# A change to a kernel

A Trainium2 kernel in raw Bass. Each change is traced through the code before it is run; then its result is given, and at the end why.

## The inputs

From the reference program:

~~~python
D_MODEL = 1024
BATCH = 1
SEQ = 256
DEPTH = 1
PLE_DIM = 256
MIX_WIDTH = D_MODEL
HG_WIDTH = D_MODEL // 2
HG_HEADS = 4
HG_DK = HG_WIDTH // HG_HEADS
HG_DV = HG_WIDTH // HG_HEADS
HG_CHUNK = 64
SB_WIDTH = MIX_WIDTH - HG_WIDTH
SB_HEADS = 8
SB_DH = SB_WIDTH // SB_HEADS
SB_BLOCK = 128
D_FF = -(-8 * D_MODEL // (3 * 256)) * 256
IN_COLS = 4 * HG_WIDTH + 3 * SB_WIDTH
EPS = 1e-6
D_MIX = D_MODEL
D_LRU = D_MIX // 2
LRU_HEADS = 8
LRU_HEAD_DIM = D_LRU // LRU_HEADS
CONV_WIDTH = 4
LRU_C = 8.0
D_GLA = D_MIX - D_LRU
GLA_HEADS = 4
GLA_DV = D_GLA // GLA_HEADS
GLA_DK = GLA_DV // 2
GLA_GATE_RANK = 16
GLA_GATE_NORM = 16.0
GLA_CHUNK = 64
N_GROUPS = 4
EXPERTS_PER_GROUP = 8
N_EXPERTS = N_GROUPS * EXPERTS_PER_GROUP
TOP_K = 2
D_EXPERT = D_MODEL // 2
MOE_BLOCK = 256
D_IN_PROJ = 2 * D_LRU + 2 * GLA_HEADS * GLA_DK + 2 * D_GLA + GLA_GATE_RANK
_drawn_inputs = setup_inputs
def setup_inputs(seed=0):
    out = dict(first_inputs(seed))
    for name, value in second_inputs(seed + 1).items():
        if name != "x":
            out[name + "_2"] = value
    return out
def setup_inputs(seed=0):
    import zlib
    import numpy as np
    out = dict(_drawn_inputs(seed))
    spreads = {}
    factors = {'conv_b_2': 3.393,
     'lru_br_2': 23.312,
     'lru_bi_2': 7.56,
     'gla_ba_2': 8.0,
     'b_coarse_2': 28.581,
     'b_fine_2': 8.0}
    for name, (base, spread) in spreads.items():
        noise = np.random.default_rng([zlib.crc32(name.encode()), seed]).standard_normal(out[name].shape)
        drawn = base * np.exp(spread * noise) if base else spread * noise
        out[name] = __import__('jax').numpy.asarray(drawn.astype(out[name].dtype))
    for name, factor in factors.items():
        out[name] = (out[name] * factor).astype(out[name].dtype)
    return out
~~~

## The kernel

This version passes the check below. Parts that the changes do not touch are left out, as marked.

~~~python
from contextlib import ExitStack
import concourse.bass as bass
from concourse import mybir
F32 = mybir.dt.float32
F32R = mybir.dt.float32r
I32 = mybir.dt.int32
U32 = mybir.dt.uint32
ALU = mybir.AluOpType
ACT = mybir.ActivationFunctionType
AX = mybir.AxisListType
P = 128
EPS = 1e-6
SQRT_2_OVER_PI = 0.7978845608028654
GELU_CUBIC = 0.044715
NEG_BIG = -1.0e30
def build_program(nc, d, out):
    T, D = d["x"].shape[1:]
    KT = D // P
    TT = T // P
# ... lines 20 to 23 left out
    HW = d["hg_out_norm"].shape[1]
    HT = HW // P
    HG_HEADS = HT
    SB_DH = 64
    SB_HEADS = HW // SB_DH
    SCALE_SB = float(SB_DH) ** -0.5
    GLA_HEADS, GLA_DK = 4, 64
    GLA_QT = GLA_HEADS * GLA_DK // P
    GLA_CHUNK = 64
# ... lines 33 to 43 left out
    CH = 2048
    assert (T, D, DE, NE) == (256, 1024, 512, 32) and HW == 512
    ctx = ExitStack()
    with ctx:
        def sb(name, shape, dt=F32):
            return ctx.enter_context(nc.sbuf_tensor(name, shape, dt))
        shared, outs = {}, 0
        for n, (norm, tiles) in enumerate((("n1", KT), ("nhg", HT), ("nsb", HT), ("npost", KT),
                                           ("nffn", KT), ("nfpost", KT), ("nmix2", KT),
                                           ("nffn2", KT))):
            for part in ("ss", "rms", "rinv"):
                shared[f"{norm}_{part}"] = (f"norm_{part}", n)
# ... lines 56 to 69 left out
        for n, layer in enumerate(("proj1", "wout1", "ffn", "pgate", "proj2", "wout2")):
            for part in ("hi", "lo"):
                shared[f"{layer}_src_{part}"] = (f"src_{part}", 4 * n)
# ... lines 73 to 76 left out
            for name in names:
                shared.setdefault(name, (name, 1))
# ... lines 79 to 86 stand in the diff
                           ("lru_root", 1), ("gout_ready", 1), ("og_out", 2), ("og_sq", 2),
# ... lines 88 to 94 stand in the diff
                           ("b64_ready", 8), ("b256_ready", 2), ("la_ready", 4), ("gi_ready", 1),
                           ("gelu_a", 2), ("gelu_in", 1), ("a2_ready", 1), ("lru_m", 1),
                           ("gelu_y", 1), ("u_ready", 1), ("lru_h", 4), ("og_rinv", 2),
# ... lines 98 to 104 stand in the diff
                          ("ohg_done", 2), ("osb_done", 2), ("y_done", 1), ("pp_done", 4))),
                ("pe_b", (("glr_done", 1), ("gv_done", 2), ("ga_done", 1), ("lgate_done", 2),
# ... lines 107 to 114 left out
        def sem(name):
            name, _ = shared.get(name, (name, 0))
            if name not in sems:
                sems[name] = ctx.enter_context(nc.semaphore(name))
            return sems[name]
        def with_float32r(name, shape):
            at = -(-nc.sbuf_base // 32) * 32
            plain = sb(name, shape)
            return plain, nc.alloc_sbuf_tensor_at(name + "_r", shape, F32R, offset=at)
        Wlo, Wlo_r = with_float32r("Wlo", [P, 6 * CH])
        Whi, Whi_r = with_float32r("Whi", [P, 6 * CH])
        slot = [Wlo[:, i * CH:(i + 1) * CH] for i in range(6)]
        slot += [Whi[:, i * CH:(i + 1) * CH] for i in range(6)]
        slot_r = [Wlo_r[:, i * CH:(i + 1) * CH] for i in range(6)]
        slot_r += [Whi_r[:, i * CH:(i + 1) * CH] for i in range(6)]
        projR = sb("projR", [P, (IN1 // P) * T])
        R24, R24_r = with_float32r("R24", [P, 3 * KT * T])
        hT = sb("hT", [P, KT * T])
        mixin = sb("mixin", [P, KT * T])
        G4 = sb("G4", [P, HT * T])
        T4, T4_r = with_float32r("T4", [P, HT * T])
        V4 = sb("V4", [P, TT * HW])
        SV4 = sb("SV4", [P, TT * HW])
        S4 = sb("S4", [P, HT * T])
        SX2 = sb("SX2", [P, HT * P])
        rms = sb("rms", [P, HT * T])
        uT = R24[:, 0:KT * T]
        sq = R24[:, KT * T:2 * KT * T]
        xk = R24[:, 2 * KT * T:3 * KT * T]
# ... lines 144 to 158 stand in the diff
        brow = sb("brow", [P, P])
        vec = sb("vec", [P, P])
        badaT = sb("badaT", [P, 6 * KT])
        modT = sb("modT", [P, 6 * KT])
        small = sb("small", [P, 64])
# ... lines 164 to 175 left out
        bank = [ctx.enter_context(nc.psum_tensor(f"bank{i}", [P, 512], F32)) for i in range(8)]
        def tile(region, k, n=1):
            return region[:, k * T:(k + n) * T]
        def half(region, k, t):
            return region[:, k * T + t * P:k * T + (t + 1) * P]
# ... lines 181 to 191 left out
        def upto(name, value=1):
            _, before = shared.get(name, (name, 0))
            return sem(name), value + before
# ... lines 195 to 256 left out
        def act_source(act, name, src, at, ready):
            for b in range(4):
                ready(b)
                act.activation(tile(R24_r[:, at[0]:at[0] + KT * T], 2 * b, 2), tile(src, 2 * b, 2),
                               ACT.Copy).then_inc(sem(f"{name}_src_hi"), 1)
        def dve_source(dve, name, src, at):
            for b in range(4):
                dve.wait_ge(*upto(f"{name}_src_hi", b + 1))
                dve.tensor_tensor(tile(R24_r[:, at[1]:at[1] + KT * T], 2 * b, 2),
                                  tile(src, 2 * b, 2),
                                  tile(R24_r[:, at[0]:at[0] + KT * T], 2 * b, 2).bitcast(F32),
                                  ALU.subtract).then_inc(sem(f"{name}_src_lo"), 1)
# ... lines 269 to 289 left out
        def act_norm(act, name, src, n, width, ready, layer=None):
# ... lines 291 to 298 left out
            act.activation(rms_of(name), bank[7][:, 0:T], ACT.Sqrt, bias=epsc[:, :],
                           scale=1.0 / width).then_inc(sem(f"{name}_rms"), 1)
# ... lines 301 to 333 left out
        gfin = rms
        gs = sb("gs", [P, 2 * KT])
        lru = sb("lru", [P, 4 * HT])
# ... lines 337 to 341 left out
        tbl = sb("tbl", [1, 2 * NE], I32)
# ... lines 343 to 345 left out
        xsT = projR[:, 0:KT * PADDED].rearrange("p (k s) -> p k s", k=KT)
# ... lines 347 to 351 left out
        PwT = G4[:, :].rearrange("p (c t) -> p c t", t=T)
        xw = [S4[:, 0:KT * WIN], S4[:, KT * WIN:2 * KT * WIN]]
        sil, hid = V4[2 * WIN:P, 0:256], V4[2 * WIN:P, 256:512]
        hidw = V4[:, 256:512]
        hidT, yb = SV4[:, 0:P], SV4[:, P:P + 256]
# ... lines 357 to 368 stand in the diff
            return mixin[:, b * 512:(b + 1) * 512]
        block = ctx.enter_context(nc.Block())
# ... lines 371 to 374 left out
        ADA_B = 6 * D // CH
# ... lines 376 to 379 left out
        def _(sp):
# ... lines 381 to 393 left out
            with sp.Fori(0, (KT - 2) // 2) as i:
                for par in range(2):
                    r = i * 2 + (1 + par)
                    for j in range(2):
                        sp.wait_ge(*upto(f"proj1_lo{j}", r * 2))
                        sp_load(sp, proj1, r, j)
                        for b in ADA_AFTER[j]:
                            sp.wait_ge(*upto(f"ada_done{b}", r))
                            ada_load(r + 1, par, b)
            for b in range(2):
                sp.wait_ge(*upto(f"ada_done{b}", KT))
# ... lines 405 to 431 left out
            for b in range(ADA_B):
                sp.wait_ge(*upto(f"ada_done{b}", KT))
# ... lines 434 to 489 left out
            sp.wait_ge(*upto("stored", 16 * TT))
        @block.gpsimd
# ... lines 492 to 518 stand in the diff
                pool.memset(second, 1.0).then_inc(sem("c1"), 1)
                pool.wait_ge(*upto("c1", n + 1))
                pool.affine_select(out=second, in_=second, compare_op=ALU.is_ge, fill=0.0, base=0,
                                   pattern=[[-2 * L, P // (2 * L)], [0, L]], channel_multiplier=1
                                   ).then_inc(sem("c1"), 1)
                pool.wait_ge(*upto("c1", n + 2))
                pool.affine_select(out=second, in_=second, compare_op=ALU.is_ge, fill=0.0, base=L - 1,
                                   pattern=[[2 * L, P // (2 * L)], [0, L]], channel_multiplier=-1
                                   ).then_inc(sem("c1"), 1)
                n += 3
            ch = lmask[:, CHUNK, :].rearrange("p (n l) -> p n l", l=GLA_CHUNK)
            pool.memset(ch, 1.0).then_inc(sem("c1"), 1)
            pool.wait_ge(*upto("c1", n + 1))
            pool.affine_select(out=ch, in_=ch, compare_op=ALU.is_ge, fill=0.0, base=0,
                               pattern=[[GLA_CHUNK, P // GLA_CHUNK], [1, GLA_CHUNK]],
                               channel_multiplier=-1).then_inc(sem("c1"), 1)
            pool.wait_ge(*upto("c1", n + 2))
            pool.affine_select(out=ch, in_=ch, compare_op=ALU.is_ge, fill=0.0, base=0,
                               pattern=[[-GLA_CHUNK, P // GLA_CHUNK], [0, GLA_CHUNK]],
                               channel_multiplier=1).then_inc(sem("c1"), 1)
            pool.affine_select(out=lmask[:, DIAG, :], in_=lmask[:, DIAG, :],
                               compare_op=ALU.not_equal, fill=1.0, base=0, pattern=[[-1, P]],
                               channel_multiplier=1).then_inc(sem("c1"), 1)
            pool.wait_ge(*upto("crep_ready", KT))
            with pool.Fori(0, KT - 1) as i:
                pool.wait_ge(*upto("ada_done2", i + 1))
                pool.tensor_copy(cnow, crep[:, bass.ds(i * 32 + 32, 32)]
# ... lines 546 to 553 stand in the diff
            pool.memset(wrb[:, :], 0.0).then_inc(sem("bd_zero"), 1)
            pool.memset(wib[:, :], 0.0).then_inc(sem("bd_zero"), 1)
            pool.wait_ge(*upto("vT_done"))
            pool.iota(iot[:, :], pattern=[[1, SLOTS]], base=0, channel_multiplier=0,
                      allow_small_or_imprecise_dtypes=True).then_inc(sem("iotas"), 1)
            pool.iota(iotg[:, :], pattern=[[0, TT], [1, NE]], base=0, channel_multiplier=0,
# ... lines 560 to 585 stand in the diff
                    pool.wait_ge(*upto(part, tiles * (b + 1)))
                    pool.tensor_tensor(tile(hT, 2 * b, 2), tile(hT, 2 * b, 2), tile(mixT, 2 * b, 2),
                                       ALU.add).then_inc(sem(name), 1)
# ... lines 589 to 627 left out
        def _(act):
# ... lines 629 to 642 left out
            act.wait_ge(*upto("c0", 7))
            act_norm(act, "n1", hT, KT, D, lambda b: act.wait_ge(*upto("hT_ready", b + 1)))
            act.wait_ge(*upto("vT_done"))
            act.activation(vec[:, 0:NV], bank[4][:, 0:NV], ACT.Copy).then_inc(sem("vec_ready"), 1)
            act.activation(badaT[:, :], bank[4][:, P:P + 6 * KT], ACT.Copy
                           ).then_inc(sem("vec_ready"), 1)
            act.activation(pT[:, :], bank[5][:, :], ACT.Copy).then_inc(sem("pT_ready"), 1)
            act.wait_ge(*upto("lbd_ready"))
            act.activation(small[:, 4:8], small[:, 0:4], ACT.Sigmoid).then_inc(sem("lb_ready"), 1)
            act.activation(small[:, 8:12], small[:, 0:4], ACT.Sigmoid, scale=-1.0
                           ).then_inc(sem("lb_ready"), 1)
            act.wait_ge(*upto("vec_ready", 2))
            act.activation(small[:, 16:24], vec[:, VO["c_2"]:VO["c_2"] + KT], ACT.Sigmoid
                           ).then_inc(sem("csig_ready"), 1)
            act_first(act, proj1)
            act_source(act, "proj1", uT, SRC_HI, lambda b: act.wait_ge(*upto("n1_out", 2 * b + 2)))
            act_dense(act, proj1, projR)
            act.wait_ge(*upto("proj1_out0", IN1 // 512))
            act.wait_ge(*upto("proj1_out1", IN1 // 512))
            act.activation(T4[:, :], tile(projR, 4, 4), ACT.Sigmoid).then_inc(sem("hg_sig"), 1)
            act.activation(S4[:, :], tile(projR, 0, 4), ACT.Sigmoid).then_inc(sem("hg_sig"), 1)
            act.wait_ge(*upto("f_ready", 4))
# ... lines 665 to 696 stand in the diff
                act.wait_ge(*upto("sx_ready", h + 1))
                act.activation(zb[:, h * 384:(h + 1) * 384], zb[:, h * 384:(h + 1) * 384], ACT.Exp
                               ).then_inc(sem("a_ready"), 1)
            for b in range(2):
                act.wait_ge(*upto("ohg_done", b + 1))
                act.activation(tile(mixin, 2 * b, 2), bank[b][:, :], ACT.Copy
                               ).then_inc(sem("ohg_out"), 1)
            act_norm(act, "nhg", mixin, HT, HW, lambda b: act.wait_ge(*upto("ohg_out", b + 1)))
            for b in range(2):
                act.wait_ge(*upto("osb_done", b + 1))
                act.activation(tile(mixin, HT + 2 * b, 2), bank[2 + b][:, :], ACT.Copy
# ... lines 708 to 722 left out
            act.activation(slot_r[6], slot[0], ACT.Copy).then_inc(sem("gate_hi"), 1)
            act.wait_ge(*upto("up_full", 16))
            act.activation(slot_r[8], slot[1], ACT.Copy).then_inc(sem("up_hi"), 1)
            act_norm(act, "nffn", hT, KT, D, lambda b: act.wait_ge(*upto("h1_ready", b + 1)))
            act.wait_ge(*upto("wout1_out1", 2))
            act_source(act, "ffn", uT, SRC_HI, lambda b: act.wait_ge(*upto("nffn_out", 2 * b + 2)))
            def ffn_parts(i, last):
# ... lines 730 to 732 left out
                if not last:
                    act.wait_ge(*upto("gate_full", i * 16 + 32))
                    act.activation(slot_r[6], slot[0], ACT.Copy).then_inc(sem("gate_hi"), 1)
                act.wait_ge(*upto("down_full", i * 16 + 16))
                act.wait_ge(*upto("down_done", i))
                act.activation(slot_r[10], slot[4], ACT.Copy).then_inc(sem("down_hi"), 1)
                act.wait_ge(*upto("hid_ready", i + 1))
                act.activation(T4_r[:, 0:512], S4[:, 512:1024], ACT.Copy).then_inc(sem("hid_hi"), 1)
                if not last:
                    act.wait_ge(*upto("up_full", i * 16 + 32))
                    act.wait_ge(*upto("up_done", i + 1))
                    act.activation(slot_r[8], slot[1], ACT.Copy).then_inc(sem("up_hi"), 1)
# ... lines 745 to 760 left out
            act.activation(lru[:, 0:HT], lam, ACT.Abs).then_inc(sem("lam"), 1)
            act.wait_ge(*upto("lam", 1))
            act.activation(lru[:, 0:HT], lru[:, 0:HT], ACT.Exp, scale=-1.0).then_inc(sem("lam"), 1)
            act.wait_ge(*upto("lam", 2))
            act.activation(lru[:, 0:HT], lru[:, 0:HT], ACT.Ln, bias=1.0).then_inc(sem("lam"), 1)
            act_dense(act, pgate, mixT, ACT.Sigmoid)
            def shift(name, mod_tile):
                for k in range(KT):
                    act.wait_ge(*upto(f"{name}_out", k + 1))
                    act.activation(tile(uT, k), tile(uT, k), ACT.Identity,
                                   bias=modT[:, mod_tile + k:mod_tile + k + 1]
# ... lines 772 to 779 left out
            act.activation(glr[:, :], bank[4][0:GATE_RANK, 0:T], ACT.Copy).then_inc(sem("glr_out"), 1)
# ... lines 781 to 787 left out
            for k in range(GLA_QT):
                act.activation(lsx[:, k * T:(k + 1) * T], bank[4][:, k * T:(k + 1) * T], ACT.Identity,
                               bias=v("gla_ba_2", k)).then_inc(sem("ga"), 1)
            act.wait_ge(*upto("ga", 2))
            act.activation(lsx[:, 512:1024], lsx[:, 0:512], ACT.Abs).then_inc(sem("ga"), 1)
# ... lines 793 to 800 left out
            act.activation(e2[0], b64, ACT.Exp, scale=IG).then_inc(sem("ge_ready"), 1)
            act.activation(e2[1], b64, ACT.Exp, scale=-IG).then_inc(sem("ge_ready"), 1)
            for n in range(2):
                act.wait_ge(*upto("gd_ready", 2 * n + 2))
                act.activation(e2[n], e2[n], ACT.Exp, scale=IG).then_inc(sem("ge_ready"), 1)
            for n, (b0, dst, bias) in enumerate(((0, T4, "lru_br_2"), (2, G4, "lru_bi_2"))):
                act.wait_ge(*upto("lgate_done", n + 1))
                for k in range(HT):
                    act.activation(tile(dst, k), bank[b0 + k // 2][:, (k % 2) * T:(k % 2 + 1) * T],
                                   ACT.Sigmoid, bias=v(bias, k)).then_inc(sem("lgate_out"), 1)
            act.wait_ge(*upto("la_ready", HT))
            act.activation(A8, T4[:, :], ACT.Exp).then_inc(sem("lru_a"), 1)
            act.activation(th, T4[:, :], ACT.Tanh, scale=-1.0).then_inc(sem("lru_th"), 1)
            act.wait_ge(*upto("gelu_in"))
            act.activation(gel, gel, ACT.Tanh, scale=SQRT_2_OVER_PI).then_inc(sem("gelu_tanh"), 1)
# ... lines 816 to 819 left out
            for b in range(2):
# ... lines 821 to 823 left out
                act.activation(tile(XC, 2 * b, 2), bank[b][:, :], ACT.Copy).then_inc(sem("og_out"), 1)
# ... lines 825 to 829 left out
            for b in range(2):
                act.wait_ge(*upto("og_ss", b + 1))
                act.activation(rms[:, b * 512:(b + 1) * 512], bank[2 + b][:, :], ACT.Sqrt,
                               bias=epsc[:, :], scale=1.0 / P).then_inc(sem("og_rms"), 1)
# ... lines 834 to 839 left out
            act.activation(lgT, bank[0][0:NL, 0:T], ACT.Copy).then_inc(sem("lgt_out"), 1)
            act.wait_ge(*upto("cs_ready"))
            act.activation(rt[:, 0:TT * NG], rt[:, 0:TT * NG], ACT.Exp).then_inc(sem("ec_ready"), 1)
# ... lines 843 to 847 left out
            act.activation(rs[:, 8:8 + TT], rs[:, 8:8 + TT], ACT.Exp).then_inc(sem("e21_ready"), 1)
# ... lines 849 to 861 left out
            def window(par, name, count):
# ... lines 863 to 870 left out
                act.activation(yb, bank[4 + par][:, 0:256], ACT.Copy).then_inc(sem(f"{name}y_out{par}"), 1)
# ... lines 872 to 900 left out
            for t in range(TT):
# ... lines 902 to 905 left out
                act.activation(rs[:, 22 + t:23 + t], rs[:, 20 + t:21 + t], ACT.Sqrt, bias=epsc[:, :],
                               scale=1.0 / D).then_inc(sem("fin_rms"), 1)
        @block.tensor
        def _(pe):
# ... lines 910 to 929 left out
            def ada(n, par, b, c, first, last):
# ... lines 931 to 935 left out
                mm.then_inc(sem(f"ada_done{b}"), 1)
# ... lines 937 to 958 left out
            for n, first in enumerate((8, 24)):
                for t in range(TT):
                    if n:
                        pe.wait_ge(*upto("vtok_ready", t + 1))
                    for c in range(4):
                        mm = pe.transpose(bank[2 + t][:, c * P:(c + 1) * P],
                                          half(projR, first + c, t), ident[:, :])
                    mm.then_inc(sem("vtok_done"), 1)
            pe.wait_ge(*upto("vtok_ready", 2 * TT))
            for h in range(SB_HEADS):
                if h >= 4:
                    pe.wait_ge(*upto("z_out", h - 3))
                r = slice((h % 2) * 64, (h % 2) * 64 + 64)
                q, k = tile(projR, 16 + h // 2)[r, :], tile(projR, 20 + h // 2)[r, :]
                pe.matmul(bank[h % 4][:, 0:256], k[:, 0:P], q[:, 0:T], start=True, stop=True)
# ... lines 974 to 983 stand in the diff
                        if L == P and t:
# ... lines 985 to 1020 stand in the diff
            for h in range(HG_HEADS):
                o = bank[h // 2][:, (h % 2) * T:(h % 2 + 1) * T]
                v0, v1 = (V4[:, t * HW + h * P:t * HW + (h + 1) * P] for t in range(TT))
                pe.matmul(o[:, 0:P], v0, half(S4, h, 0), start=True, stop=True)
                pe.matmul(o[:, P:T], v0, SX2[:, h * P:(h + 1) * P], start=True, stop=False)
                mm = pe.matmul(o[:, P:T], v1, half(S4, h, 1), start=False, stop=True)
                if h % 2:
                    mm.then_inc(sem("ohg_done"), 1)
            for h in range(SB_HEADS):
                pe.wait_ge(*upto("a_ready", h + 1))
                a = zb[:, h * 384:(h + 1) * 384]
# ... lines 1032 to 1121 left out
            for n, L in enumerate((0, 64, P)):
# ... lines 1123 to 1125 left out
                for h in range(GLA_HEADS):
                    r = slice((h % 2) * 64, (h % 2) * 64 + 64)
                    for t in range(TT):
                        if L == P and t:
                            continue
                        kt, qt = (0, 1) if L == P else (t, t)
# ... lines 1132 to 1308 left out
        def _(dve):
# ... lines 1310 to 1312 left out
            dve.tensor_tensor(small[:, 0:4], vec[:, g:g + HT], vec[:, g + HT:g + 2 * HT],
                              ALU.subtract).then_inc(sem("lbd_ready"), 1)
            dve_norm(dve, "n1", hT, lambda k: v("attn_pre_norm", k), uT, KT)
            dve.wait_ge(*upto("csig_ready"))
# ... lines 1317 to 1320 left out
            for k in range(KT):
                dve.tensor_scalar(crep[:, k * 32:(k + 1) * 32], ones[:, 0:32], csil[:, k:k + 1], None,
                                  ALU.mult).then_inc(sem("crep_ready"), 1)
            dve_first(dve, proj1)
            dve_source(dve, "proj1", uT, SRC_HI)
            dve_dense(dve, proj1)
            dve.wait_ge(*upto("lb_ready", 2))
            dve.wait_ge(*upto("hg_sig", 1))
            for h in range(HT):
                dve.tensor_scalar(tile(T4, h), tile(T4, h), small[:, 8 + h:9 + h],
                                  small[:, 4 + h:5 + h], ALU.mult, ALU.add
                                  ).then_inc(sem("f_ready"), 1)
            dve.wait_ge(*upto("hg_sig", 2))
            dve.wait_ge(*upto("proj1_out0", IN1 // 512))
            dve.tensor_tensor(tile(projR, 0, 4), tile(projR, 0, 4), S4[:, :], ALU.mult
                              ).then_inc(sem("q_ready"), 1)
            dve.wait_ge(*upto("hg_sig", 4))
            for h in range(HT):
                dve.tensor_scalar(tile(projR, 4 + h), tile(projR, 4 + h), small[:, 8 + h:9 + h], None,
# ... lines 1340 to 1402 stand in the diff
                    modT[:, b * 16:(b + 1) * 16].rearrange("p (j c) -> p j c", c=4),
                    bank[4 + b][:, :].rearrange("p (c j r) -> p j c r", c=4, r=32)[:, :, :, 0],
                    badaT[:, b * 16:(b + 1) * 16].rearrange("p (j c) -> p j c", c=4), ALU.add
                ).then_inc(sem("mod_ready"), 1)
# ... lines 1407 to 1414 stand in the diff
            dve.wait_ge(*upto("nhg_out", HT))
            dve.tensor_tensor(mixin[:, 0:HT * T], mixin[:, 0:HT * T], tile(projR, 12, 4), ALU.mult
# ... lines 1417 to 1424 left out
            def lo(raw, hi, dst, name, count):
                dve.wait_ge(*upto(f"{name}_hi", count))
                dve.tensor_tensor(dst, raw, hi.bitcast(F32), ALU.subtract
# ... lines 1428 to 1430 left out
            dve_norm(dve, "nffn", hT, lambda k: v("ffn_pre_norm", k), uT, KT)
            dve_source(dve, "ffn", uT, SRC_HI)
# ... lines 1433 to 1456 left out
            dve.wait_ge(*upto("mod_ready", ADA_B))
            for n, (name, sc) in enumerate((("g_mix_2", KT), ("g_ffn_2", 4 * KT))):
                dve.scalar_tensor_tensor(out=gs[:, n * KT:(n + 1) * KT], in0=modT[:, sc:sc + KT],
                                         scalar=1.0, in1=vec[:, VO[name]:VO[name] + KT],
                                         op0=ALU.add, op1=ALU.mult).then_inc(sem("gs_ready"), 1)
# ... lines 1462 to 1477 left out
            for k in range(HT):
                dve.tensor_scalar(tile(XC, k), tile(projR, k), v("conv_w_2", 3 * HT + k),
                                  v("conv_b_2", k), ALU.mult, ALU.add).then_inc(sem("conv"), 1)
            for sh in range(1, 4):
                for k in range(HT):
                    dve.wait_ge(*upto("conv", HT * (sh - 1) + k + 1))
                    dve.scalar_tensor_tensor(
                        out=tile(XC, k)[:, sh:T], in0=tile(projR, k)[:, 0:T - sh],
                        scalar=v("conv_w_2", (3 - sh) * HT + k), in1=tile(XC, k)[:, sh:T],
                        op0=ALU.mult, op1=ALU.add).then_inc(sem("conv"), 1)
            dve.wait_ge(*upto("ga", 5))
            ls = lsx[:, 0:512]
            dve.scalar_tensor_tensor(out=ls, in0=ls, scalar=0.0, in1=lsx[:, 512:1024], op0=ALU.min,
                                     op1=ALU.subtract).then_inc(sem("ls_ready"), 1)
# ... lines 1492 to 1513 left out
            for n, L in enumerate((64, P)):
                bv, ev = blocks(b256, L), blocks(e2[n], L)
                ref = bv[:, :, L - 1:L].to_broadcast([P, 512 // (2 * L), L])
# ... lines 1517 to 1530 left out
            for n, L in enumerate((64, P)):
                dve.wait_ge(*upto("ge_ready", 3 + n))
                ev, o = blocks(e2[n], L), (n + 1) % 2
                if n:
                    dve.wait_ge(*upto("gl_done", 2))
                dve.tensor_tensor(blocks(k2[o], L)[:, :, 0:L], blocks(gk, L)[:, :, 0:L],
                                  ev[:, :, 0:L], ALU.mult).then_inc(sem("gqk_ready"), 1)
# ... lines 1538 to 1553 left out
            dve.tensor_tensor(G4[:, :], G4[:, :], XC, ALU.mult).then_inc(sem("gi_ready"), 1)
# ... lines 1555 to 1609 left out
            def step(ins):
# ... lines 1611 to 1778 left out
~~~

## The check

Each version is built for the chip and then run in the instruction-level simulator with its race detector on. The run must end, and the outputs must be finite and agree with the reference within bounds. A version can fail by a data race, a semaphore race, a deadlock, NaN or inf, wrong values, a read of memory that it has not written, or a refusal by the build. The simulator fills memory that was never written with NaN and refuses most reads of bytes that still belong to an earlier tile.

## Change 1, to the kernel above

~~~diff
--- before.py
+++ after.py
@@ -79,8 +79,8 @@
         levels = 8
         for engine, steps in (
                 ("act_a", (("hT_ready", 4), ("vec_ready", 2), ("pT_ready", 1), ("lb_ready", 2),
-                           ("csig_ready", 1), ("hg_sig", 4), ("g_ready", 1), ("vtok_ready", 4),
-                           ("z_out", 8), ("e_ready", levels), ("a_ready", 8),
+                           ("csig_ready", 1), ("hg_sig", 4), ("vtok_ready", 4),
+                           ("half_kept", 2 * (levels - 1)), ("a_ready", 8),
                            ("ohg_out", 2), ("osb_out", 2), ("y_out", 4), ("pp_out", 4))),
                 ("act_b", (("lam", 3), ("glr_out", 1), ("gv_out", 2), ("ga", 5), ("ge_ready", 4),
                            ("lgate_out", 8), ("lru_a", 1), ("lru_th", 1), ("gelu_tanh", 1),
@@ -88,7 +88,7 @@
                            ("og_rms", 2), ("lgt_out", 1), ("ec_ready", 1), ("h2tok", 4),
                            ("e21_ready", 1), ("x2tok", 4), ("xs_out", 8), ("pwt_out", 2), ("yt_out", 8))),
                 ("dve_a", (("lbd_ready", 1), ("csil_ready", 1), ("crep_ready", 8), ("f_ready", 4),
-                           ("q_ready", 1), ("k_ready", 4), ("hgate_ready", 1), ("b_ready", 4),
+                           ("q_ready", 1), ("k_ready", 4), ("hgate_ready", 1), ("z_out", 8),
                            ("mod_ready", 3),
                            ("sx_ready", 8), ("ohg_ready", 1), ("ple_ready", 4))),
                 ("dve_b", (("gs_ready", 2), ("lam_v", 3), ("conv", 16), ("ls_ready", 1),
@@ -98,7 +98,7 @@
                            ("og_normed", 2), ("x2_ready", 8), ("cs_ready", 1), ("a_set", 1),
                            ("dm_ready", 1), ("h2lo", 4), ("tbl_ready", 2), ("psel_ready", 2), ("pw_ready", 2),
                            ("x3_ready", 4))),
-                ("pool_a", (("lv_zero", 5), ("z_pos", 8), ("sp_full", 8), ("lm_ready", 8),
+                ("pool_a", (("lv_zero", 1),
                             ("h1_ready", 4), ("h2_ready", 4), ("h3_ready", 4))),
                 ("pe_a", (("xT_done", 4), ("vT_done", 1), ("vtok_done", 4), ("z_done", 8),
                           ("lv_done", levels + 1), ("mod_done", 3), ("sx_done", 8),
@@ -144,15 +144,14 @@
         mixT = Whi[:, 5 * CH:6 * CH]
         zb = Whi[:, 0:3072]
         lb_ = Whi[:, 3072:6144]
-        eb = Whi[:, 6144:9216]
         ident = sb("ident", [P, P])
         ones = sb("ones", [P, T])
-        tri_ge = sb("tri_ge", [P, P])
+        ntri_ge = sb("ntri_ge", [P, P])
         tri_lt = sb("tri_lt", [P, P])
         LEVELS = [1, 2, 4, 8, 16, 32, 64]
         lmask = sb("lmask", [P, 9, P])
         DIAG, CHUNK = 7, 8
-        negm = sb("negm", [P, 3 * P])
+        nones = sb("nones", [P, P])
         bigm = sb("bigm", [P, 3 * P])
         epsc = sb("epsc", [P, 1])
         vrow = sb("vrow", [P, P])
@@ -357,12 +356,17 @@
         ystok = projR[:, 0:SLOTS // P * D]
         Wx = [Whi, Wlo]
         WG, WU, WD = 0, KT * DE, 2 * KT * DE
-        qd = [sq[:, 0:1024], sq[:, 1024:2048]]
-        kd = [xk[:, 0:1024], xk[:, 1024:2048]]
-        ed = [uT[:, 0:1024], uT[:, 1024:2048]]
+        qd = [sq[:, 0:1024], sq[:, 1024:2048], uT[:, 0:1024]]
+        kd = [xk[:, 0:1024], xk[:, 1024:2048], uT[:, 1024:2048]]
         ALL_LEVELS = LEVELS + [P]
         NC1 = 3 * len(LEVELS) + 4
-        hb = G4[:, :]
+        tot = {1: T4[:, :]}
+        for n, L in enumerate(LEVELS[1:]):
+            tot[L] = rms[:, 1024 - 1024 // 2 ** n:1024 - 1024 // 2 ** (n + 1)]
+        def level_q(li):
+            return qd[li % 3]
+        def level_k(li):
+            return kd[li % 3] if li else tile(projR, 4, 4)
         def blocks(ap, L):
             return ap.rearrange("p (n l) -> p n l", l=2 * L)
         def mod_row(b):
@@ -492,27 +496,26 @@
         def _(pool):
             pool.memset(ones[:, :], 1.0).then_inc(sem("ones_set"), 1)
             pool.memset(ident[:, :], 0.0).then_inc(sem("c0"), 1)
-            pool.memset(tri_ge[:, :], 1.0).then_inc(sem("c0"), 1)
+            pool.memset(ntri_ge[:, :], -1.0).then_inc(sem("c0"), 1)
             pool.memset(tri_lt[:, :], 1.0).then_inc(sem("c0"), 1)
             pool.memset(epsc[:, :], EPS).then_inc(sem("c0"), 1)
-            pool.memset(negm[:, :], -1.0).then_inc(sem("c0"), 1)
+            pool.memset(nones[:, :], -1.0).then_inc(sem("c0"), 1)
             pool.memset(bigm[:, :], 0.0).then_inc(sem("c0"), 1)
             pool.memset(lmask[:, :, :], 0.0).then_inc(sem("c0"), 1)
             pool.wait_ge(*upto("c0", 7))
             pool.affine_select(out=ident[:, :], in_=ident[:, :], compare_op=ALU.not_equal, fill=1.0,
                                base=0, pattern=[[-1, P]], channel_multiplier=1
                                ).then_inc(sem("ident_set"), 1)
-            pool.affine_select(out=tri_ge[:, :], in_=tri_ge[:, :], compare_op=ALU.is_ge, fill=0.0,
+            pool.affine_select(out=ntri_ge[:, :], in_=ntri_ge[:, :], compare_op=ALU.is_ge, fill=0.0,
                                base=0, pattern=[[-1, P]], channel_multiplier=1
                                ).then_inc(sem("const"), 1)
             pool.affine_select(out=tri_lt[:, :], in_=tri_lt[:, :], compare_op=ALU.is_gt, fill=0.0,
                                base=0, pattern=[[1, P]], channel_multiplier=-1
                                ).then_inc(sem("const"), 1)
-            for m, fill in ((negm, 0.0), (bigm, NEG_BIG)):
-                for c in (0, 2):
-                    pool.affine_select(out=m[:, c * P:(c + 1) * P], in_=m[:, c * P:(c + 1) * P],
-                                       compare_op=ALU.is_gt, fill=fill, base=0, pattern=[[1, P]],
-                                       channel_multiplier=-1).then_inc(sem("const"), 1)
+            for c in (0, 2):
+                pool.affine_select(out=bigm[:, c * P:(c + 1) * P], in_=bigm[:, c * P:(c + 1) * P],
+                                   compare_op=ALU.is_gt, fill=NEG_BIG, base=0, pattern=[[1, P]],
+                                   channel_multiplier=-1).then_inc(sem("const"), 1)
             n = 0
             for li, L in enumerate(LEVELS):
                 second = blocks(lmask[:, li, :], L)[:, :, L:2 * L]
@@ -546,8 +549,6 @@
                                  ).then_inc(sem("cnow_ready"), 1)
             pool.wait_ge(*upto("proj1_done0", IN1 // 512))
             pool.wait_ge(*upto("proj1_done1", IN1 // 512))
-            for z in (kd[0], qd[0], kd[1], qd[1]):
-                pool.memset(z, 0.0).then_inc(sem("lv_zero"), 1)
             pool.wait_ge(*upto("q_ready"))
             pool.memset(S4[:, :], 0.0).then_inc(sem("lv_zero"), 1)
             pool.wait_ge(*upto("vtok_done", 2 * TT))
@@ -560,26 +561,6 @@
                       allow_small_or_imprecise_dtypes=True).then_inc(sem("iotas"), 1)
             pool.iota(iotc[:, :], pattern=[[0, TT], [1, NG]], base=0, channel_multiplier=0,
                       allow_small_or_imprecise_dtypes=True).then_inc(sem("iotas"), 1)
-            pool.wait_ge(*upto("const", 6))
-            pool.wait_ge(*upto("z_out", SB_HEADS))
-            for h in range(SB_HEADS):
-                pool.tensor_tensor(eb[:, h * 384:(h + 1) * 384], zb[:, h * 384:(h + 1) * 384],
-                                   bigm[:, :], ALU.add).then_inc(sem("zm_ready"), 1)
-            pool.wait_ge(*upto("sp", 1))
-            for h in range(SB_HEADS):
-                c = slice(h * 384, (h + 1) * 384)
-                pool.tensor_scalar(zb[:, c], zb[:, c], 0.0, None, ALU.max).then_inc(sem("z_pos"), 1)
-            pool.wait_ge(*upto("sp", 3))
-            for h in range(SB_HEADS):
-                c = slice(h * 384, (h + 1) * 384)
-                pool.wait_ge(*upto("z_pos", h + 1))
-                pool.tensor_tensor(lb_[:, c], zb[:, c], lb_[:, c], ALU.add
-                                   ).then_inc(sem("sp_full"), 1)
-            for h in range(SB_HEADS):
-                c = slice(h * 384, (h + 1) * 384)
-                pool.wait_ge(*upto("sp_full", h + 1))
-                pool.tensor_tensor(lb_[:, c], lb_[:, c], negm[:, :], ALU.mult
-                                   ).then_inc(sem("lm_ready"), 1)
             for name, part, tiles in (("h1_ready", "npost_out", 2), ("h2_ready", "nfpost_out", 2),
                                       ("h3_ready", "ple_ready", 1)):
                 for b in range(4):
@@ -665,32 +646,44 @@
             act.activation(tile(projR, 4, 4), tile(projR, 4, 4), ACT.Sigmoid, scale=-1.0
                            ).then_inc(sem("hg_sig"), 1)
             act.activation(G4[:, :], tile(projR, 12, 4), ACT.Sigmoid).then_inc(sem("hg_sig"), 1)
-            act.activation(T4[:, :], T4[:, :], ACT.Ln).then_inc(sem("g_ready"), 1)
             for n, dst in enumerate((V4, SV4)):
                 for t in range(TT):
                     act.wait_ge(*upto("vtok_done", n * TT + t + 1))
                     act.activation(dst[:, t * HW:(t + 1) * HW], bank[2 + t][:, :], ACT.Copy
                                    ).then_inc(sem("vtok_ready"), 1)
-            for h in range(SB_HEADS):
-                act.wait_ge(*upto("z_done", h + 1))
-                act.activation(zb[:, h * 384:(h + 1) * 384], bank[h % 4][:, 0:384], ACT.Copy,
-                               scale=SCALE_SB).then_inc(sem("z_out"), 1)
-            for li in range(len(ALL_LEVELS)):
-                act.wait_ge(*upto("d_ready", 2 * li + 2))
-                act.activation(ed[li % 2], ed[li % 2], ACT.Exp).then_inc(sem("e_ready"), 1)
-                if li == 1:
+            def soft(n):
+                step, part = n // 2, slice(n % 2 * 1536, n % 2 * 1536 + 1536)
+                if step == 0:
                     act.wait_ge(*upto("z_out", SB_HEADS))
-                    act.activation(lb_, zb, ACT.Abs).then_inc(sem("sp"), 1)
-                elif li == 2:
-                    act.wait_ge(*upto("sp", 1))
-                    act.activation(lb_, lb_, ACT.Exp, scale=-1.0).then_inc(sem("sp"), 1)
-                elif li == 3:
-                    act.wait_ge(*upto("sp", 2))
-                    act.activation(lb_, lb_, ACT.Ln, bias=1.0).then_inc(sem("sp"), 1)
-                elif li - 4 in range(ADA_B):
-                    act.wait_ge(*upto(f"ada_done{li - 4}", KT))
-                    act.activation(mod_row(li - 4), bank[li][:, :], ACT.Copy
-                                   ).then_inc(sem("ada_row"), 1)
+                    act.activation(lb_[:, part], zb[:, part], ACT.Abs).then_inc(sem("sp"), 1)
+                else:
+                    act.wait_ge(*upto("sp", n - 1))
+                    if step == 1:
+                        act.activation(lb_[:, part], lb_[:, part], ACT.Exp, scale=-1.0
+                                       ).then_inc(sem("sp"), 1)
+                    else:
+                        act.activation(lb_[:, part], lb_[:, part], ACT.Ln, bias=1.0
+                                       ).then_inc(sem("sp"), 1)
+            for li in range(len(ALL_LEVELS) - 1):
+                L = ALL_LEVELS[li]
+                act.wait_ge(*upto("qk_ready", 2 * li + 1))
+                if li:
+                    act.wait_ge(*upto("half_kept", 2 * li))
+                else:
+                    act.wait_ge(*upto("k_ready", 4))
+                if li >= 2:
+                    act.wait_ge(*upto("lv_done", li))
+                act.activation(blocks(level_q(li + 1), L)[:, :, 0:L],
+                               blocks(level_q(li), L)[:, :, 0:L], ACT.Copy
+                               ).then_inc(sem("half_kept"), 1)
+                act.activation(blocks(level_k(li + 1), L)[:, :, L:2 * L],
+                               blocks(level_k(li), L)[:, :, L:2 * L], ACT.Copy
+                               ).then_inc(sem("half_kept"), 1)
+                if li < 6:
+                    soft(li)
+            for b in range(ADA_B):
+                act.wait_ge(*upto(f"ada_done{b}", KT))
+                act.activation(mod_row(b), bank[4 + b][:, :], ACT.Copy).then_inc(sem("ada_row"), 1)
             act.wait_ge(*upto("ada_done1", KT))
             act_first(act, wout1)
             for h in range(SB_HEADS):
@@ -974,10 +967,18 @@
                 pe.matmul(bank[h % 4][:, 256:384], k[:, P:T], q[:, P:T], start=True, stop=True
                           ).then_inc(sem("z_done"), 1)
             pe.wait_ge(*upto("z_out", SB_HEADS))
+            pe.wait_ge(*upto("k_ready", 4))
+            pe.wait_ge(*upto("q_ready"))
+            for h in range(HG_HEADS):
+                for t in range(TT):
+                    mm = pe.matmul(bank[2 + h // 2][:, (h % 2) * T + t * P:(h % 2) * T + (t + 1) * P],
+                                   half(projR, 4 + h, t), half(projR, h, t), start=True, stop=True)
+            mm.then_inc(sem("lv_done"), 1)
             for li, L in enumerate(ALL_LEVELS):
-                pe.wait_ge(*upto("qk_ready", 2 * li + 2))
-                if li >= 2:
-                    pe.wait_ge(*upto("lv_out", 2 * (li - 1)))
+                pe.wait_ge(*upto("qk_ready", 2 * li + 1))
+                if li:
+                    pe.wait_ge(*upto("half_kept", 2 * li))
+                    pe.wait_ge(*upto("lv_out", 2 * li))
                 for h in range(HG_HEADS):
                     b = bank[2 * (li % 2) + h // 2]
                     for t in range(TT):
@@ -985,36 +986,28 @@
                             continue
                         kt, qt = (0, 1) if L == P else (t, t)
                         mm = pe.matmul(b[:, (h % 2) * T + t * P:(h % 2) * T + (t + 1) * P],
-                                       kd[li % 2][:, h * T + kt * P:h * T + (kt + 1) * P],
-                                       qd[li % 2][:, h * T + qt * P:h * T + (qt + 1) * P],
+                                       level_k(li)[:, h * T + kt * P:h * T + (kt + 1) * P],
+                                       level_q(li)[:, h * T + qt * P:h * T + (qt + 1) * P],
                                        start=True, stop=True)
                 mm.then_inc(sem("lv_done"), 1)
-            pe.wait_ge(*upto("k_ready", 4))
-            pe.wait_ge(*upto("q_ready"))
-            pe.wait_ge(*upto("lv_out", 2 * (len(ALL_LEVELS) - 1)))
-            for h in range(HG_HEADS):
-                for t in range(TT):
-                    mm = pe.matmul(bank[h // 2][:, (h % 2) * T + t * P:(h % 2) * T + (t + 1) * P],
-                                   half(projR, 4 + h, t), half(projR, h, t), start=True, stop=True)
-            mm.then_inc(sem("lv_done"), 1)
             for b in range(ADA_B):
                 pe.wait_ge(*upto("ada_row", b + 1))
                 for c in range(4):
                     mm = pe.transpose(bank[4 + b][:, c * P:(c + 1) * P],
                                       mod_row(b)[:, c * P:(c + 1) * P], ident[:, :])
                 mm.then_inc(sem("mod_done"), 1)
-            pe.wait_ge(*upto("const", 6))
+            pe.wait_ge(*upto("const", 4))
             pe.wait_ge(*upto("mod_ready", ADA_B))
             for h in range(SB_HEADS):
-                pe.wait_ge(*upto("lm_ready", h + 1))
+                pe.wait_ge(*upto("lm_ready", h // 4 + 1))
                 if h >= 2:
                     pe.wait_ge(*upto("sx_ready", h - 1))
                 b = bank[4 + h % 2]
                 lm = lb_[:, h * 384:(h + 1) * 384]
-                pe.matmul(b[:, 0:P], tri_ge[:, :], lm[:, 0:P], start=True, stop=True)
-                pe.matmul(b[:, P:T], ones[:, 0:P], lm[:, T:T + P], start=True, stop=False)
-                pe.matmul(b[:, P:T], tri_ge[:, :], lm[:, P:T], start=False, stop=True)
-                pe.matmul(b[:, T:T + P], tri_ge[:, :], lm[:, T:T + P], start=True, stop=True
+                pe.matmul(b[:, 0:P], ntri_ge[:, :], lm[:, 0:P], start=True, stop=True)
+                pe.matmul(b[:, P:T], nones[:, :], lm[:, T:T + P], start=True, stop=False)
+                pe.matmul(b[:, P:T], ntri_ge[:, :], lm[:, P:T], start=False, stop=True)
+                pe.matmul(b[:, T:T + P], ntri_ge[:, :], lm[:, T:T + P], start=True, stop=True
                           ).then_inc(sem("sx_done"), 1)
             pe.wait_ge(*upto("lv_out", 2 * (len(ALL_LEVELS) + 1)))
             pe.wait_ge(*upto("vtok_ready", 2 * TT))
@@ -1340,63 +1333,68 @@
                                   ALU.mult).then_inc(sem("k_ready"), 1)
             dve.tensor_tensor(tile(projR, 12, 4), tile(projR, 12, 4), G4[:, :], ALU.mult
                               ).then_inc(sem("hgate_ready"), 1)
-            dve.wait_ge(*upto("g_ready"))
-            dve.wait_ge(*upto("hgate_ready"))
-            for h in range(HT):
-                dve.tensor_tensor_scan(tile(G4, h), ones[:, 0:T], tile(T4, h), 0.0, ALU.mult, ALU.add
-                                       ).then_inc(sem("b_ready"), 1)
-            dve.wait_ge(*upto("b_ready", HT))
+            for h in range(SB_HEADS):
+                dve.wait_ge(*upto("z_done", h + 1))
+                if h == 0:
+                    dve.wait_ge(*upto("const", 4))
+                dve.scalar_tensor_tensor(out=zb[:, h * 384:(h + 1) * 384], in0=bank[h % 4][:, 0:384],
+                                         scalar=SCALE_SB, in1=bigm[:, :], op0=ALU.mult, op1=ALU.add
+                                         ).then_inc(sem("z_out"), 1)
+            dve.wait_ge(*upto("f_ready", HT))
             dve.wait_ge(*upto("q_ready"))
             dve.wait_ge(*upto("k_ready", HT))
-            dve.wait_ge(*upto("lv_zero", 5))
+            dve.wait_ge(*upto("lv_zero", 1))
             dve.wait_ge(*upto("c1", NC1))
-            def diffs(li):
+            def grow(li):
                 L = ALL_LEVELS[li]
+                dve.wait_ge(*upto("qk_ready", 2 * li + 1))
+                if li:
+                    dve.wait_ge(*upto("half_kept", 2 * li))
                 if li >= 2:
-                    dve.wait_ge(*upto("qk_ready", 2 * (li - 1)))
-                bv, ev = blocks(hb, L), blocks(ed[li % 2], L)
-                ref = bv[:, :, L - 1:L].to_broadcast([P, 1024 // (2 * L), L])
-                dve.tensor_tensor(ev[:, :, 0:L], ref, bv[:, :, 0:L], ALU.subtract
-                                  ).then_inc(sem("d_ready"), 1)
-                dve.tensor_tensor(ev[:, :, L:2 * L], bv[:, :, L:2 * L], ref, ALU.subtract
-                                  ).then_inc(sem("d_ready"), 1)
-            def products(li):
-                L = ALL_LEVELS[li]
-                dve.wait_ge(*upto("e_ready", li + 1))
-                if li >= 2:
-                    dve.wait_ge(*upto("lv_done", li - 1))
-                ev = blocks(ed[li % 2], L)
-                dve.tensor_tensor(blocks(kd[li % 2], L)[:, :, 0:L],
-                                  blocks(tile(projR, 4, 4), L)[:, :, 0:L], ev[:, :, 0:L], ALU.mult
+                    dve.wait_ge(*upto("lv_done", li))
+                if li:
+                    dve.wait_ge(*upto("tot_ready", li))
+                pair = tot[L].rearrange("p (n two) -> p n two", two=2)
+                def other(i):
+                    return pair[:, :, i:i + 1].to_broadcast([P, 1024 // (2 * L), L])
+                dve.tensor_tensor(blocks(level_q(li + 1), L)[:, :, L:2 * L],
+                                  blocks(level_q(li), L)[:, :, L:2 * L], other(0), ALU.mult
                                   ).then_inc(sem("qk_ready"), 1)
-                dve.tensor_tensor(blocks(qd[li % 2], L)[:, :, L:2 * L],
-                                  blocks(tile(projR, 0, 4), L)[:, :, L:2 * L], ev[:, :, L:2 * L],
-                                  ALU.mult).then_inc(sem("qk_ready"), 1)
-            def collect(li, mask):
-                dve.wait_ge(*upto("lv_done", li + 1))
-                if li:
-                    dve.wait_ge(*upto("lv_out", 2 * li))
+                dve.tensor_tensor(blocks(level_k(li + 1), L)[:, :, 0:L],
+                                  blocks(level_k(li), L)[:, :, 0:L], other(1), ALU.mult
+                                  ).then_inc(sem("qk_ready"), 1)
+                if L < 64:
+                    dve.tensor_tensor(tot[2 * L], pair[:, :, 0], pair[:, :, 1], ALU.mult
+                                      ).then_inc(sem("tot_ready"), 1)
+            def collect(n, b0, mask):
+                dve.wait_ge(*upto("lv_done", n + 1))
+                if n:
+                    dve.wait_ge(*upto("lv_out", 2 * n))
                 m = lmask[:, mask, :].bitcast(U32).unsqueeze(1).to_broadcast([P, 4, P])
                 for b in range(2):
                     dve.copy_predicated(
                         S4[:, b * 512:(b + 1) * 512].rearrange("p (n t) -> p n t", t=P), m,
-                        bank[(2 * (li % 2) if li < len(ALL_LEVELS) else 0) + b][:, :].rearrange(
-                            "p (n t) -> p n t", t=P)).then_inc(sem("lv_out"), 1)
-            diffs(0)
-            for li in range(len(ALL_LEVELS)):
-                if li + 1 < len(ALL_LEVELS):
-                    diffs(li + 1)
-                products(li)
-                if li:
-                    collect(li - 1, li - 1)
-            li = len(ALL_LEVELS) - 1
-            dve.wait_ge(*upto("lv_done", li + 1))
+                        bank[b0 + b][:, :].rearrange("p (n t) -> p n t", t=P)
+                    ).then_inc(sem("lv_out"), 1)
+            dve.tensor_tensor(level_q(0), tile(projR, 0, 4), T4[:, :], ALU.mult
+                              ).then_inc(sem("qk_ready"), 1)
+            collect(0, 2, DIAG)
+            for li in range(len(LEVELS)):
+                grow(li)
+                collect(li + 1, 2 * (li % 2), li)
+                if li == 6:
+                    dve.wait_ge(*upto("sp", 6))
+                    for n in range(2):
+                        c = slice(n * 1536, (n + 1) * 1536)
+                        dve.scalar_tensor_tensor(out=lb_[:, c], in0=zb[:, c], scalar=0.0, in1=lb_[:, c],
+                                                 op0=ALU.max, op1=ALU.add).then_inc(sem("lm_ready"), 1)
+            li = len(LEVELS)
+            dve.wait_ge(*upto("lv_done", li + 2))
             for b in range(2):
                 dve.tensor_copy(
                     SX2[:, b * 256:(b + 1) * 256].rearrange("p (h t) -> p h t", t=P),
                     bank[2 * (li % 2) + b][:, :].rearrange("p (h t) -> p h t", t=T)[:, :, 0:P]
                 ).then_inc(sem("lv_out"), 1)
-            collect(li + 1, DIAG)
             for b in range(ADA_B):
                 dve.wait_ge(*upto("mod_done", b + 1))
                 dve.tensor_tensor(
@@ -1407,8 +1405,7 @@
             for h in range(SB_HEADS):
                 c = slice(h * 384, (h + 1) * 384)
                 dve.wait_ge(*upto("sx_done", h + 1))
-                dve.wait_ge(*upto("zm_ready", h + 1))
-                dve.tensor_tensor(zb[:, c], bank[4 + h % 2][:, 0:384], eb[:, c], ALU.add
+                dve.tensor_tensor(zb[:, c], bank[4 + h % 2][:, 0:384], zb[:, c], ALU.add
                                   ).then_inc(sem("sx_ready"), 1)
             dve_first(dve, wout1)
             dve_norm(dve, "nhg", mixin, lambda k: v("hg_out_norm", k), mixin, HT)
~~~

### Trace

1. The hunks in order.
   - Semaphore tables: `act_a` drops `g_ready`, `z_out` and `e_ready` and gains `half_kept` 14. `dve_a` swaps `b_ready` for `z_out` 8. `pool_a` keeps `lv_zero` 1 and the h's.
   - Constants: `eb` is gone, `tri_ge` becomes `ntri_ge`, `negm` becomes `nones`.
   - Buffers: `qd` and `kd` become three deep (sq, xk, uT). `tot` lives in T4 and rms.
   - Pool: `const` increments fall to 4. The four zero memsets and the softplus work go.
   - Act: Ln, the z copies and the level Exp go. `soft(n)` and half copies arrive, and `mod_row` copies move last.
   - PE: the diagonal goes first, in banks 2 and 3. Level waits change, and the sx matmuls use negative constants.
   - DVE: z evacuation with mask, `grow`, the new `collect`, and `lm_ready`. The sx add reads `zb`.

2. Do table counts and order match the increments, since names share one semaphore with an offset?
   - Act issues `vtok_ready` 4, then `half_kept` over `range(7)`, two each, 14 in all, which equals `2 * (levels - 1)`. `a_ready` follows.
   - DVE issues `f_ready`, `q_ready`, `k_ready`, `hgate_ready`, eight `z_out`, `mod_ready` 3, `sx_ready` 8, as listed.
   - Pool has one `lv_zero` before `h1_ready`.
   - `qk_ready`, `tot_ready`, `lm_ready`, `sp` and `lv_out` are in no printed group. Lines 56 to 69, 73 to 76 and 107 to 114 are left out.
   - The printed offsets agree.

3. Constants. `c0` still gets seven increments: ident, `ntri_ge`, `tri_lt`, epsc, `nones`, bigm, lmask. `const` gets 2 + 2 = 4, and PE and DVE both wait for 4. Any other wait on 6, or use of a deleted name, would be in unprinted lines.

4. Is the recurrence right?
   - `level_q(0)` is q times f, and `level_k(0)` is k. At L=1 the mask keeps s = t-1, giving q_t f_t k_s.
   - `grow` multiplies second-half q by the first half's total and first-half k by the second half's total. The other halves are copied by Act. So level q holds the product from its L-block's start to t, and level k the product from s+1 to its block's end. Their product is f over s+1..t.
   - After li=6, blocks of 128 are complete, which suits the final k block 0 with q block 1.
   - The halves formerly zero now hold finite values, and `collect` copies only where the lmask row permits. The last level reads only block (0,1), for which every element is wanted.
   - The values are right.

5. Sizes of `tot`. L=2 takes rms 0:512, L=4 takes 512:768, L=64 takes 992:1008, which is 16 = 1024/64 columns. L=1: `pair` is [P,512,2] and `other(0)` broadcasts to [P,512,1], matching blocks [P,512,1]. L=8: [P,64,2] against [P,64,8]. L=64: [P,8,2] against [P,8,64]. `tot_ready` rises six times (L=1..32), and `grow(6)` waits for 6. Each level's total is written before it is read.

6. Is rms free? Its n1 use feeds uT, then proj1, whose completion Act awaits before `hg_sig`, which DVE awaits. Its next printed writer, `nhg`, waits through `ohg_out` and `ohg_done` on PE's `lv_out` 18. T4's old Ln is gone, so it stays f, guarded by `f_ready`. Both are clear.

7. Could a level buffer be overwritten while it is in use?
   - li=0: Act waits `qk_ready` 1 and `k_ready` 4. Act and DVE fill opposite halves of `qd[1]` and `kd[1]`, whose proj1 readers are finished.
   - li=1: both need `qk_ready` 3 and `half_kept` 2, and write uT, whose source readers precede the finished projection.
   - li=2: buffer 0 is rewritten. PE level 0 read it and raised `lv_done` to 2 (the diagonal is 1), and both engines wait for 2. Act's wait for `qk_ready` 5 covers DVE's reads of level 0; DVE's wait for `half_kept` 4 covers Act's.
   - li=6: the target is buffer 1, last used by level 4, whose `lv_done` is 6. Both wait for 6.
   - Concurrent Act and DVE writes interleave at L=1, stride two elements, in disjoint 4-byte words. Only a detector working on whole spans would object.

8. PSUM.
   - DVE empties z banks 0..3; PE at h=4 waits `z_out` 1, and the diagonal waits for all 8. Level 0 then takes banks 0 and 1.
   - Level 1 takes banks 2 and 3 after `lv_out` 2, meaning the diagonal was collected. Level 2 needs 4, meaning level 0's collect, n=1, is done. Level 7 takes banks 2 and 3 after `lv_out` 14, level 5's collect.
   - SX2 waits for `lv_done` 9 and reads `bank[2 + b]`, only the written columns 0:128 and 256:384. The diagonal writes every 128-column block before its full-bank read.
   - The total of `lv_out` is 16 + 2 = 18, as PE expects. The Trainium skill's PSUM page says one bank and quadrant must not serve two engines at once; these waits keep them apart.

9. Does any circle of waits exist? Act finishes vtok, then needs `qk_ready` 1. DVE needs z from PE, `lv_zero` and `c1`, none of which needs the later Act work. `collect(0)` needs only the diagonal, which waits on `z_out`, k and q. PE level 0 needs `qk_ready` 1. `grow(0)` precedes `collect(1)`, so PE level 1 gets 3, and Act supplies 2. At li=6 Act needs `qk_ready` 13 = 1 + 12 from `grow(5)`. PE level 7 needs 15 and 14, both reachable. DVE's wait `sp` 6 follows Act's li=5, already past by then. No cycle shows.

10. Softplus. `zb` is scale times z plus bigm, so a masked cell is -1e30. Abs, Exp of the negative and Ln with bias 1 give 0; max(z,0) gives 0, so a masked cell contributes 0, as the mask multiplication did. `ntri_ge` and `nones` supply the sign. `soft` waits: n=2 waits 1, n=3 waits 2, n=4 waits 3, n=5 waits 4, each the same part's preceding step. The two parts span heads 0..3 and 4..7, so `lm_ready` `h // 4 + 1` fits. The final add uses masked z, as `eb` did.

11. Same-engine hazards on DVE. The vector page warns that a read of its own earlier write needs a semaphore. `grow` waits `qk_ready` and `tot_ready`, `collect` waits `lv_out` 2n, `level_q(0)` waits `f_ready` and `q_ready`, and lm reads `zb` behind `sp`, which follows `z_out`. The sx add writes `zb` after `sx_done`, itself behind `lm_ready`. Each is fenced.

12. Operand legality. The z evacuation takes one PSUM input and one SBUF input; `copy_predicated` still takes one PSUM tensor; other new operands are SBUF fp32. Pool touches no PSUM. SBUF shrinks, as negm was three blocks wide.

13. Mod rows. `mod_row(b)` reads `bank[4 + b]`, the same banks as the old `bank[li]`, after `ada_done`. PE transposes wait `ada_row`, and sx on banks 4 and 5 waits `mod_ready` 3.

14. Weighing: no printed line fails. The riskiest new access is the rewrite of buffer 0 at li=2 by Act and DVE together, closed by `wait_ge(*upto("lv_done", li))` and the crossed `half_kept` and `qk_ready` waits. Remaining doubt lies in unprinted lines that might use a deleted name or count. The forecast is a pass.

Verdict before the run: it passes the check (chance of passing: 85 in 100).

### Result

The version passed the check. It also gave the right result on a Trainium2 chip.

## Why change 1 passed

A near version failed with a data race:

~~~text
RaceCondition: Single-core race (core 0)
READ(R24) without proper synchronization with prior op WRITE(R24) which is DVE instruction #70, but this READ is only synchronized with DVE instructions through #69.
Prior Instruction I-4475 : DVE TensorTensor wait:S[c1]>=25 out=[dt.float32@R24_set+2048:[[6144, 128], [1, 1024]]] in=[dt.float32@projR_set:[[7168, 128], [1, 1024]], dt.float32@T4_set:[[1024, 128], [1, 1024]]] op=AluOpType.mult  update:S[qk_ready]++1
Current Instruction I-4479 : DVE TensorTensor out=[dt.float32@R24_set+3073:[[6144, 128], [2, 512]]] in=[dt.float32@R24_set+2049:[[6144, 128], [2, 512]], dt.float32@T4_set:[[1024, 128], [2, 512]]] op=AluOpType.mult  update:S[qk_ready]++1
~~~

From that version to this one:

~~~diff
--- before.py
+++ after.py
@@ -1348,6 +1348,6 @@
             def grow(li):
                 L = ALL_LEVELS[li]
+                dve.wait_ge(*upto("qk_ready", 2 * li + 1))
                 if li:
-                    dve.wait_ge(*upto("qk_ready", 2 * li + 1))
                     dve.wait_ge(*upto("half_kept", 2 * li))
                 if li >= 2:
~~~

The weakest place is the first trip of `grow`. `level_q(0)` is written by a DVE multiply that raises `qk_ready` to 1, and `grow(0)`, on the same engine, reads its odd columns. The line that orders them is `dve.wait_ge(*upto("qk_ready", 2 * li + 1))`, which asks for 1 at li = 0.

The near version kept that wait under `if li:`, so trip 0 skipped it. Its message names this pair. I-4475 writes R24 from +2048, the 1024 columns of `qd[0]`, and updates `qk_ready`. I-4479 reads R24 from +2049 with step 2 and writes from +3073, the second halves of `qd[1]`.

`collect(0, 2, DIAG)` between them waits only for `lv_done` 1, the diagonal matmul, which does not depend on I-4475. Later trips were fenced in both versions.

The rule comes from the message, and the Trainium skill's VectorE page agrees: DVE program order does not make a read-after-write safe. That page also measured that one intervening DVE op removes the stale read, and two `copy_predicated` calls stand between here. Harm from the near version on a chip is therefore unclear, and not run.

The trace in hindsight. The forecast was right. Step 11 decided it: it applied the same-engine rule and named `grow`'s `qk_ready` wait, though without spelling out that li = 0 asks for 1. Step 7 gives only Act's `qk_ready` 1 at that trip.

The numbers recount correctly: `half_kept` 14, `lv_out` 16 + 2 = 18, `qk_ready` 13 before Act's li = 6, `lv_done` 6 for reuse of buffer 1, and rms slices ending at 1008. 

Steps 2 and 3 rested on left-out lines for the unprinted semaphore groups and other uses of deleted names. The pass settles both for this build. It also settles step 7's doubt whether the detector objects to the interleaved Act and DVE writes.

To carry over. When a raw Bass loop gains a producer before its first trip, check that the wait on it also runs at index 0 and is not inside an `if li:`, even when producer and reader are both on DVE.
